# A change to a kernel

A Trainium2 kernel in raw Bass. Each change is traced through the code before it is run; then its result is given, and at the end why.

## The inputs

From the reference program:

~~~python
D_MODEL = 1024
BATCH = 1
SEQ = 256
DEPTH = 2
GRID_W = 64
Q_BLOCK = 128
HEAD_DIM = 64
ROPE_THETA = 10000.0
EPS = 1e-6
NEG_INF = -1e30
A_HEADS = 8
A_KV_HEADS = 2
B_HEADS = 8
B_BRANCHES = ((128, 1), (512, 4), (2048, 16))
NUM_BUCKETS = 32
REL_MAX_DISTANCE = 1024
C_HEADS = 16
C_Q_RANK = 256
C_KV_RANK = 128
C_NOPE_DIM = 64
C_ROPE_DIM = 32
C_V_DIM = 64
D_FF = 4 * D_MODEL
A_Q_W = A_HEADS * HEAD_DIM
A_KV_W = A_KV_HEADS * HEAD_DIM
B_W = B_HEADS * HEAD_DIM
AB_IN_W = A_Q_W + 2 * A_KV_W + 3 * B_W
AB_OUT_IN = A_Q_W + B_W
C_DOWN_W = C_Q_RANK + C_KV_RANK + C_ROPE_DIM
C_QK_DIM = C_NOPE_DIM + C_ROPE_DIM
C_OUT_IN = C_HEADS * C_V_DIM
N_EVEN = (DEPTH + 1) // 2
N_ODD = DEPTH // 2
N_MIXERS = 4
RMS_EPS = 1e-6
D_FF_2 = ((8 * D_MODEL // 3 + 255) // 256) * 256
DA_HEAD_DIM = 64
DA_HEADS = D_MODEL // (2 * DA_HEAD_DIM)
DA_QBLOCK = 128
RT_HEADS = 4
RT_KEY_DIM = D_MODEL // RT_HEADS
RT_VAL_DIM = 2 * RT_KEY_DIM
RT_CHUNK = 128
SG_WIDTH = 3 * D_MODEL
SG_GROUPS = 8
def setup_inputs(seed=0):
    out = dict(first_inputs(seed))
    for name, value in second_inputs(seed + 1).items():
        if name != "x":
            out[name + "_2"] = value
    return out
def setup_inputs(seed=0):
    import zlib
    import numpy as np
    out = dict(_drawn_inputs(seed))
    spreads = {}
    factors = {'norm_mix_g': 4.603,
     'a_q_norm_g': 8.0,
     'a_k_norm_g': 8.0,
     'c_q_norm_g': 8.0,
     'c_kv_norm_g': 4.633,
     'ffn1_norm_2': 3.913,
     'ffn2_norm_2': 5.488,
     'da_q_gain_2': 7.313,
     'da_k_gain_2': 7.709,
     'da_subln_2': 10.739,
     'rt_subln_2': 58.045}
    for name, (base, spread) in spreads.items():
        noise = np.random.default_rng([zlib.crc32(name.encode()), seed]).standard_normal(out[name].shape)
        drawn = base * np.exp(spread * noise) if base else spread * noise
        out[name] = __import__('jax').numpy.asarray(drawn.astype(out[name].dtype))
    for name, factor in factors.items():
        out[name] = (out[name] * factor).astype(out[name].dtype)
    return out
~~~

## The kernel

This version passes the check below. Parts that the changes do not touch are left out, as marked.

~~~python
from contextlib import ExitStack
import math
import numpy as np
import concourse.bass as bass
from concourse import mybir
F32 = mybir.dt.float32
F32R = mybir.dt.float32r
BF16 = mybir.dt.bfloat16
ALU = mybir.AluOpType
ACT = mybir.ActivationFunctionType
AX_X = mybir.AxisListType.X
P = 128
# ... lines 13 to 16 left out
SLAB = 2048
IN_W = SLAB // KC
OUT_K = SLAB // D
RAW = 6
SPLIT = 3
# ... lines 22 to 24 left out
HD = 64
A_HEADS, B_HEADS, C_HEADS, DA_HEADS, RT_HEADS = 8, 8, 16, 8, 4
C_NOPE, C_ROPE, C_RANK = 64, 32, 256
# ... lines 28 to 44 left out
FIRST = {}
# ... lines 46 to 85 left out
C_ALL = C_DEC + RT_HEADS * TB * T
KR_TAB = 4 * T + T + P
G_AQ, G_AK, G_CQ, G_CKV, G_DQ, G_DK, G_SUB, G_RT = 0, 1, 2, 4, 5, 6, 7, 8
G_ALL = G_RT + RT_HEADS * RT_DV // P
def after(static, i, step):
    return static if i is None else i * step + static
def program(nc, weights, x, gains, columns, consts, rel_bias, lam, rope_gain, scratch, out):
    with ExitStack() as ctx:
# ... lines 94 to 97 left out
        raw = sb("raw", [P, RAW, SLAB])
        whi = sb("whi", [P, SPLIT, SLAB], F32R)
        wlo = sb("wlo", [P, SPLIT, SLAB], F32R)
# ... lines 101 to 138 left out
        decay = tabs[:, 0:RT_HEADS * TB * T].rearrange("p (h n) -> p h n", h=RT_HEADS)
# ... lines 140 to 142 left out
        raw_loaded = [sem(f"raw_loaded{k}") for k in range(RAW)]
        hi_ready = sem("hi_ready")
        lo_ready = sem("lo_ready")
# ... lines 146 to 165 left out
        def S(name):
            if name not in SEMS:
                SEMS[name] = sem(name)
            return SEMS[name]
        def W(part, n, k, lo, hi, width=IN_W):
            return part[:, n % SPLIT, k * width + lo:k * width + hi]
        def first_high(act, part):
            half = slice(part * SLAB // 2, (part + 1) * SLAB // 2)
            if part == 0:
                act.wait_ge(S("first_half"), 16)
            else:
                act.wait_ge(raw_loaded[0], 16)
            nc.scalar.copy(whi[:, 0, half], raw[:, 0, half]).then_inc(S("first_half") if part == 0 else hi_ready, 1)
        def first_low(dve, part):
            half = slice(part * SLAB // 2, (part + 1) * SLAB // 2)
            if part == 0:
                dve.wait_ge(S("first_half"), 17)
            else:
                dve.wait_ge(hi_ready, 1)
            nc.vector.tensor_tensor(wlo[:, 0, half], raw[:, 0, half], whi[:, 0, half].bitcast(F32),
                                    ALU.subtract).then_inc(S("first_half") if part == 0 else lo_ready, 1)
        def split_high(act, m, i=None):
            act.wait_ge(raw_loaded[m % RAW], after(16 * (m // RAW + 1), i, 16))
            if m >= SPLIT:
                act.wait_ge(slab_used, after(m - SPLIT + 1, i, RAW))
            nc.scalar.copy(whi[:, m % SPLIT, :], raw[:, m % RAW, :]).then_inc(hi_ready, 1)
        def split_low(dve, m, i=None):
            dve.wait_ge(hi_ready, after(m + 1, i, RAW))
            nc.vector.tensor_tensor(wlo[:, m % SPLIT, :], raw[:, m % RAW, :],
                                    whi[:, m % SPLIT, :].bitcast(F32),
                                    ALU.subtract).then_inc(lo_ready, 1)
        def split_low_half(dve, m, part):
            if part == 0:
                dve.wait_ge(hi_ready, m + 1)
            half = slice(part * SLAB // 2, (part + 1) * SLAB // 2)
# ... lines 201 to 206 stand in the diff
            return nc.tensor.matmul(out_ap, sl, mh, start=False, stop=last)
        def project_features(n, bank, blocks=(0, 1)):
            for j in blocks:
                for k in range(KC):
                    mm = three(bank[:, j * T:(j + 1) * T],
                               W(whi, n, k, j * P, (j + 1) * P), W(wlo, n, k, j * P, (j + 1) * P),
                               xh[:, k, :], xl[:, k, :], k == 0, k == KC - 1)
            return mm
        def high_side(n, bank, j):
            for k in range(KC):
                for side in (xh, xl):
                    nc.tensor.matmul(bank[:, j * T:(j + 1) * T], W(whi, n, k, j * P, (j + 1) * P), side[:, k, :],
                                     start=k == 0 and side is xh, stop=False)
        def low_side(n, bank, j):
            for k in range(KC):
                mm = nc.tensor.matmul(bank[:, j * T:(j + 1) * T], W(wlo, n, k, j * P, (j + 1) * P), xh[:, k, :],
                                      start=False, stop=k == KC - 1)
            return mm
        def project_wide(n, banks, blocks=(0, 1)):
            for j in blocks:
                bank = banks[j]
                for k0 in range(0, KC, 2):
                    for k in (k0, k0 + 1):
                        mm = nc.tensor.matmul(bank, W(whi, n, k, j * P, (j + 1) * P),
                                              xhl[:, k, :, :].rearrange("p a n -> p (a n)"), start=k == 0, stop=False)
                    for k in (k0, k0 + 1):
                        mm = nc.tensor.matmul(bank[:, 0:T], W(wlo, n, k, j * P, (j + 1) * P), xh[:, k, :],
                                              start=False, stop=k == KC - 1)
            return mm
        def project_tokens(n, bank, lo=0, hi=IN_W, blocks=range(TB)):
            w = hi - lo
            for t in blocks:
                for k in range(KC):
                    mm = three(bank[:, t * w:(t + 1) * w],
                               xh[:, k, t * P:(t + 1) * P], xl[:, k, t * P:(t + 1) * P],
                               W(whi, n, k, lo, hi), W(wlo, n, k, lo, hi), k == 0, k == KC - 1)
            return mm
        def project_out(n, fh, fl, first=False, last=False, blocks=range(TB), halves=range(2),
                        rows=range(OUT_K)):
            for t in blocks:
                for k in rows:
                    for half in halves:
                        sl = slice(half * 512, half * 512 + 512)
                        mm = three(accs[:, 2 * t + half, :],
                                   fh(k)[:, t * P:(t + 1) * P], fl(k)[:, t * P:(t + 1) * P],
                                   W(whi, n, k, sl.start, sl.stop, D),
                                   W(wlo, n, k, sl.start, sl.stop, D),
                                   first and k == 0, last and k == OUT_K - 1)
            return mm
        def last_slabs(pe, n, f0, f1, q, ready=None, between=None, begun=False):
            if not begun:
                pe.wait_ge(lo_ready, n + 1)
# ... lines 259 to 262 left out
            pe.wait_ge(lo_ready, n + 2)
# ... lines 264 to 278 left out
        def first_tokens(pe, n, q, bank):
            def part(t, first, low):
                for k in range(first, first + 4):
# ... lines 282 to 285 left out
                    else:
                        nc.tensor.matmul(dst, xh[:, k, t * P:(t + 1) * P], W(whi, n, k, 0, T), start=k == 0,
                                         stop=False)
                        nc.tensor.matmul(dst, xh[:, k, t * P:(t + 1) * P], W(wlo, n, k, 0, T), start=False,
                                         stop=False)
                return mm if low else None
            pe.wait_ge(lo_ready, n + 1)
# ... lines 293 to 309 left out
        def first_block(pe, bank):
            def part(t, first, sides):
                for k in range(first, first + 4):
                    act, weight = (xl if sides == "lh" else xh), (wlo if sides == "hl" else whi)
# ... lines 314 to 331 left out
            pe.wait_ge(lo_ready, 1)
# ... lines 333 to 340 left out
        def second_slab(pe, n, bank):
            for t in range(TB):
# ... lines 343 to 347 left out
                pe.wait_ge(lo_ready, n + 1)
                for k in range(KC):
                    mm = nc.tensor.matmul(dst, xh[:, k, t * P:(t + 1) * P], W(wlo, n, k, 0, T), start=False,
                                          stop=k == KC - 1)
            return mm
        def first_wide(pe, n, q):
            def part(first, low):
                for j in range(2):
                    bank = accs[:, j, 0:T]
                    for k in range(first, first + 4):
# ... lines 358 to 360 left out
                        else:
                            nc.tensor.matmul(bank, W(whi, n, k, j * P, (j + 1) * P), xh[:, k, :],
                                             start=k == 0, stop=False)
                            nc.tensor.matmul(bank, W(wlo, n, k, j * P, (j + 1) * P), xh[:, k, :],
                                             start=False, stop=False)
                return mm if low else None
            pe.wait_ge(lo_ready, n + 1)
# ... lines 368 to 377 left out
            pe.wait_ge(lo_ready, n + 2)
# ... lines 379 to 426 left out
        def first_side(act, parts):
            for b in parts:
                t, c0 = b // 2, 4 * (b % 2)
                act.wait_ge(turned, b + 1)
                for c in range(4):
                    ins = nc.scalar.activation(xh[:, c0 + c, t * P:(t + 1) * P], up[b][:, c * P:(c + 1) * P],
                                               ACT.Copy, scale=first_cols[:, c0 + c:c0 + c + 1])
# ... lines 434 to 451 left out
        def raw_scalar(act, q, s, n):
            if q == 0:
# ... lines 454 to 459 left out
                split_high(act, n + 1)
                for t in range(TB):
                    act.wait_ge(x_loaded[t], 16)
                act.sem_inc(h_ready, len(PIECES))
# ... lines 464 to 470 left out
            split_high(act, n + 1)
# ... lines 472 to 496 left out
        def half_bias(dve, s):
            dve.wait_ge(sum_ready, tick(s, 1))
            nc.vector.tensor_scalar(half_sum[:, :], ssq[:, 1:2], 1.0 / D, EPS, ALU.mult, ALU.add
                                    ).then_inc(half_ready, 1)
        def raw_stats(dve, s):
            half_bias(dve, s)
            dve.wait_ge(sum_ready, tick(s, 2))
            nc.vector.tensor_scalar(mean_eps[:, s % 2, 0:1], ssq[:, 0:1], 1.0 / D, EPS, ALU.mult, ALU.add
                                    ).then_inc(half_ready, 1)
            dve.wait_ge(half_ready, STATS[s] + 2)
            nc.vector.scalar_tensor_tensor(mean_eps[:, s % 2, 1:2], ssq[:, 2:3], 1.0 / D, half_sum[:, :],
                                           ALU.mult, ALU.add).then_inc(half_ready, 1)
        def final_stats(dve):
# ... lines 510 to 515 left out
            nc.vector.scalar_tensor_tensor(half_sum[:, :], final_ssq[:, 1:2], 1.0 / D, final_eps[:, 1:2],
                                           ALU.mult, ALU.add).then_inc(half_ready, 1)
            nc.vector.scalar_tensor_tensor(mean_eps[:, second, 0:1], final_ssq[:, 0:1], 1.0 / D, final_eps[:, 0:1],
                                           ALU.mult, ALU.add).then_inc(half_ready, 1)
            dve.wait_ge(half_ready, STATS[FINAL_Q + 1] + 2)
            nc.vector.scalar_tensor_tensor(mean_eps[:, second, 1:2], final_ssq[:, 2:3], 1.0 / D, half_sum[:, :],
                                           ALU.mult, ALU.add).then_inc(half_ready, 1)
# ... lines 523 to 547 left out
        def norm_vector(dve, q, s, n, u=None, factor=1.0):
            if q == 0:
# ... lines 550 to 555 left out
                dve.sem_inc(xn_ready, len(PIECES))
                split_low(dve, n + 1)
                raw_stats(dve, s)
                return
            split_low(dve, n)
# ... lines 561 to 572 left out
            if q in TOKEN_Q:
                split_low(dve, n + 1)
                take_low(dve, q, (3,))
            else:
                take_low(dve, q, (3,))
                split_low(dve, n + 1)
# ... lines 579 to 583 left out
        def add_piece(dve, u, p, n, factor):
# ... lines 585 to 594 left out
            if u in SCALED:
                dve.wait_ge(S("scale_ready"), SCALES.index(SCALED[u]) + 1)
                factor = scale_out[:, SCALED[u] % 2, t:t + 1]
            nc.vector.scalar_tensor_tensor(
                h[:, t, lo:hi], accs[:, 2 * t + lo // 512:2 * t + hi // 512, :].rearrange("p a n -> p (a n)"),
                factor, h[:, t, lo:hi], ALU.mult, ALU.add).then_inc(h_ready, 1)
# ... lines 601 to 613 left out
        def feed(name, kind):
# ... lines 615 to 623 left out
            return order, ins, RAW // (ins + 1)
        def run_feed(eng, name, kind, step):
            order, ins, per = feed(name, kind)
            turns = (len(order) - 4) // RAW
            for s in order[:2]:
                step(eng, name, kind, s, None, per)
            with eng.Fori(0, turns) as i:
                for s in order[2:2 + RAW]:
                    step(eng, name, kind, s, i, per)
            for s in order[2 + turns * RAW:]:
                step(eng, name, kind, s, None, per)
        def run_feed_tensor(pe, name, kind, q, q_next):
# ... lines 636 to 639 left out
            turns = (len(order) - 4) // RAW
            for s in order[2:2 + RAW]:
                feed_tensor(pe, name, kind, s, None, per)
            with pe.Fori(1, turns) as i:
                for s in order[2:2 + RAW]:
                    feed_tensor(pe, name, kind, s, i, per)
            for s in order[2 + turns * RAW:-2]:
# ... lines 647 to 659 left out
        def feed_tensor(pe, name, kind, s, i, per):
            what, g, j, n = s
            pe.wait_ge(lo_ready, after(n + 1, i, RAW))
# ... lines 663 to 678 left out
        def feed_scalar(act, name, kind, s, i, per):
            what, g, j, n = s
            if ahead(n, name, kind, 1):
                split_high(act, n + 2, i)
# ... lines 683 to 690 left out
            if kind == "mlp":
                act.wait_ge(slab_used, after(n + 1, i, RAW))
                nc.scalar.copy(flat2(slot), first_parts if begin else sum_parts(g == 1)[1]).then_inc(S("feed_side"), 1)
            elif j == 0:
                act.wait_ge(slab_used, after(n + 1, i, RAW))
                nc.scalar.copy(flat2(slot), first_parts if begin else sum_parts(0)[1]).then_inc(S("feed_side"), 1)
            else:
                act.wait_ge(S("feed_sum"), after(SUMS[name] + 3 * g + 2, i, 3 * per))
                nc.scalar.activation(slot, slot, ACT.Silu).then_inc(S("feed_act"), 1)
                act.wait_ge(slab_used, after(n + 1, i, RAW))
# ... lines 701 to 705 left out
        def feed_vector(dve, name, kind, s, i, per):
            what, g, j, n = s
            if ahead(n, name, kind, 2):
                split_low(dve, n + 2, i)
# ... lines 710 to 717 left out
            def whole(part, second):
                if begin:
                    dve.sem_inc(S("feed_sum"), 1)
                else:
                    nc.vector.tensor_tensor(flat2(part), sum_parts(second)[0], flat2(part), ALU.add
# ... lines 723 to 780 left out
        def kind_bank(kind):
            s = KINDS.index(kind)
# ... lines 783 to 798 left out
        def ab_tensor(pe):
            def piece(s, j):
                n = n_ab + s
                if j == 0:
                    if s in (3, 4):
                        pe.wait_ge(hi_ready, n + 1)
                    else:
                        pe.wait_ge(lo_ready, n + 1)
# ... lines 807 to 815 left out
                if s in (3, 4) and j == 0:
                    high_side(n, ab_bank(s), 0)
                    pe.wait_ge(lo_ready, n + 1)
# ... lines 819 to 855 left out
            def turn(u):
# ... lines 857 to 889 left out
            pe.wait_ge(lo_ready, n_ab + 3)
# ... lines 891 to 898 left out
            turn(0)
            for c in range(1, 6):
                scores(c)
                turn(2 * c - 1)
# ... lines 903 to 907 left out
                turn(2 * c)
            scores(6)
            turn(11)
            pe.wait_ge(lo_ready, n_abo + 1)
# ... lines 912 to 917 left out
            turn(12)
            scores(7)
            turn(13)
            pe.wait_ge(lo_ready, n_abo + 2)
# ... lines 922 to 924 left out
            turn(14)
            out_piece(1, blocks=(1,), halves=(0,))
            turn(15)
# ... lines 928 to 932 left out
        def ab_scalar(act):
            def high(s):
                split_high(act, n_ab + s)
# ... lines 936 to 941 left out
            def root(i):
                act.wait_ge(S("ab_sums"), i + 1)
                act.wait_ge(S("scale_ready"), SCALES.index("ab_eps") + 1)
                g = GROUPS[KINDS[i]]
                for t in range(TB):
                    ins = nc.scalar.activation(std8[:, i % 2, g * t:g * t + g], sums8[:, i % 2, g * t:g * t + g],
                                               ACT.Sqrt, bias=eps_ab[:, t:t + 1], scale=1.0 / HD)
# ... lines 949 to 953 left out
            def v_copy(s, dst, lo):
                act.wait_ge(slab_used, n_ab + s + 1)
                act.wait_ge(rstd_ready, ROOTS[0] + 1)
                for t in range(TB):
                    ins = nc.scalar.activation(dst[:, t, :], ab_bank(s)[:, t * T + lo:(t + 1) * T], ACT.Copy,
                                               scale=rstd[:, t:t + 1])
                ins.then_inc(S("ab_v"), 1)
            def exps(u):
# ... lines 962 to 964 left out
                for b in range(TB):
                    dst = prob4[:, u % 4, b * T:(b + 1) * T]
                    src = dst if u >= A_HEADS else head_bank(u)[:, b * T:(b + 1) * T]
                    nc.scalar.activation(dst, src, ACT.Exp, bias=nmx[:, u % 4, b:b + 1], scale=HD ** -0.5,
# ... lines 969 to 1017 left out
        def ab_vector(dve):
            def low(s):
                split_low(dve, n_ab + s)
            def sums(i):
# ... lines 1022 to 1024 left out
                nc.vector.tensor_reduce(sums8[:, i % 2, 0:TB * g],
                                        square_tok[:, 0:TB * g * HD].rearrange("p (g n) -> p g n", n=HD),
                                        AX_X, ALU.add).then_inc(S("ab_sums"), 1)
            def normed(i):
# ... lines 1029 to 1034 left out
                scale = rstd8[:, i % 2, 0:TB * g].rearrange("p (t h) -> p t h", t=TB).unsqueeze(3).broadcast_to(
                    [P, TB, g, HD])
                nc.vector.tensor_tensor(unit, by_head(kind_bank(kind)), scale, ALU.mult).then_inc(S("ab_normed"), 1)
            def roped(i):
# ... lines 1039 to 1055 left out
                nc.vector.tensor_tensor(flat, flat, flat_cross, ALU.add).then_inc(S("ab_roped"), 1)
# ... lines 1057 to 1064 left out
            def front(u):
# ... lines 1066 to 1070 left out
                else:
# ... lines 1072 to 1075 left out
                    for b in range(TB):
                        nc.vector.tensor_tensor_reduce(
                            prob4[:, u % 4, b * T:(b + 1) * T], head_bank(u)[:, b * T:(b + 1) * T],
                            toep[:, i, (1 - b) * P:(1 - b) * P + T], 1.0, -3.0e38, ALU.add, ALU.max,
# ... lines 1080 to 1115 left out
            for c in range(1, 8):
                front(2 * c)
                front(2 * c + 1)
                if c == 1:
                    dve.wait_ge(S("rope_ready"), 7)
                    nc.vector.tensor_tensor(roped_tok, roped_tok, cross_tok, ALU.add).then_inc(S("ab_roped"), 1)
                if c in (1, 2, 4, 5):
                    plain((1, 2, 4, 5).index(c))
# ... lines 1124 to 1134 left out
        def table_vector(dve):
            dve.wait_ge(S("rel_table"), 1)
            nc.vector.scalar_tensor_tensor(tab_sb[:, :], up[3][:, :], 8.0, cnt_sb[:, :],
                                           ALU.mult, ALU.add).then_inc(S("rel_sum"), 1)
# ... lines 1139 to 1153 left out
        def c_tensor(pe):
# ... lines 1155 to 1160 left out
            def queries(w, bank):
                n = n_c + (2 if w < 4 else 4)
                for m in range(2):
                    j = 2 * (w % 4) + m
                    for k in range(2):
                        mm = three(bank[:, m * T:(m + 1) * T], W(whi, n, k, j * P, (j + 1) * P, D),
                                   W(wlo, n, k, j * P, (j + 1) * P, D), cqh[:, k, :], cql[:, k, :], k == 0, k == 1)
                return mm
            def keys(w, bank):
                n = n_c + 3
                for m in range(2):
                    j = 2 * w + m
                    mm = three(bank[:, m * T:(m + 1) * T], whi[:, n % SPLIT, j * P:(j + 1) * P],
                               wlo[:, n % SPLIT, j * P:(j + 1) * P], ckh, ckl, True, True)
                return mm
            def vals(t, hf, bank):
                n = n_c + 3
                sl = slice(1024 + hf * 512, 1536 + hf * 512)
                return three(bank, ckh[:, t * P:(t + 1) * P], ckl[:, t * P:(t + 1) * P],
                             whi[:, n % SPLIT, sl], wlo[:, n % SPLIT, sl], True, True)
# ... lines 1181 to 1193 left out
            def turn(u):
# ... lines 1195 to 1219 left out
            pe.wait_ge(lo_ready, n_c + 2)
# ... lines 1221 to 1224 left out
            pe.wait_ge(lo_ready, n_c + 3)
# ... lines 1226 to 1233 left out
            pe.wait_ge(lo_ready, n_c + 4)
# ... lines 1235 to 1248 left out
            turn(0)
            scores(1)
            turn(1)
            pe.wait_ge(S("c_low_half"), 1)
            pe.wait_ge(lo_ready, n_c + 5)
# ... lines 1254 to 1256 left out
            turn(2)
            scores(2)
            turn(3)
# ... lines 1260 to 1263 left out
            turn(4)
            scores(3)
            turn(5)
# ... lines 1267 to 1272 left out
            turn(6)
            scores(4)
            turn(7)
            pe.wait_ge(S("c_low_half"), 2)
            pe.wait_ge(lo_ready, n_co + 1)
# ... lines 1278 to 1283 left out
            turn(8)
            scores(5)
            turn(9)
# ... lines 1287 to 1290 left out
            turn(10)
            scores(6)
            turn(11)
            pe.wait_ge(lo_ready, n_co + 2)
# ... lines 1295 to 1298 left out
            turn(12)
            scores(7)
            turn(13)
# ... lines 1302 to 1304 left out
            turn(14)
            pe.wait_ge(lo_ready, n_co + 3)
            pe.wait_ge(S("att_o_low"), C_BASE // 2 + 6)
            out_piece(2, 0, 0)
            turn(15)
# ... lines 1310 to 1314 left out
        def c_scalar(act):
            def gained(dst, src, column):
                return nc.scalar.activation(dst, src, ACT.Copy, scale=cols[:, column:column + 1])
            def root(i):
                act.wait_ge(S("c_sq"), i + 1)
                for t in range(TB):
                    ins = nc.scalar.activation(std8[:, i, t:t + 1], c_sums[:, i, t:t + 1], ACT.Sqrt,
                                               bias=eps_ab[:, t:t + 1], scale=1.0 / (C_RANK if i else P))
# ... lines 1323 to 1335 left out
            def exps(u):
# ... lines 1337 to 1339 left out
                for b in range(TB):
                    nc.scalar.activation(prob4[:, u % 4, b * T:(b + 1) * T], head_bank(u)[:, b * T:(b + 1) * T],
                                         ACT.Exp, bias=nmx[:, u % 4, b:b + 1], scale=scale_c[:, b:b + 1],
# ... lines 1343 to 1350 left out
            split_high(act, n_c + 2)
# ... lines 1352 to 1354 left out
            split_high(act, n_c + 3)
# ... lines 1356 to 1364 left out
            act.wait_ge(S("scale_ready"), SCALES.index("c_eps") + 1)
            root(0)
            split_high(act, n_c + 4)
# ... lines 1368 to 1395 left out
            split_high(act, n_co)
# ... lines 1397 to 1402 left out
            split_high(act, n_co + 1)
            for c in range(4, 8):
# ... lines 1405 to 1409 left out
                if c in (4, 6):
                    split_high(act, n_co + c // 2)
            turned_copy(15)
            o_high(7)
            split_high(act, n_co + 4)
# ... lines 1415 to 1423 left out
        def c_vector(dve):
# ... lines 1425 to 1463 left out
            split_low(dve, n_c + 2)
# ... lines 1465 to 1470 left out
            split_low(dve, n_c + 3)
# ... lines 1472 to 1477 left out
            for t in range(TB):
                cos_part, sin_part = (kr_terms[:, t, k * C_ROPE:(k + 1) * C_ROPE].unsqueeze(1).broadcast_to(
                    [P, 4, C_ROPE]) for k in range(2))
                nc.vector.tensor_tensor(ckv_tok[:, t, P:T].rearrange("p (r n) -> p r n", r=4), cos_part, sin_part,
                                        ALU.add)
# ... lines 1483 to 1537 left out
            split_low(dve, n_co + 1)
            for c in range(5, 8):
# ... lines 1540 to 1544 left out
                if c != 6:
                    split_low(dve, n_co + (2 if c == 5 else 3))
# ... lines 1547 to 1586 left out
        def da_tensor(pe):
            def qk_part(p, part, t):
                s = 3 * p + part
                if t == 0:
                    pe.wait_ge(lo_ready, n_d + s + 1)
# ... lines 1592 to 1596 left out
                for k in range(4):
                    mm = three(qk_rows(t), xh[:, 4 * part + k, t * P:(t + 1) * P],
                               xl[:, 4 * part + k, t * P:(t + 1) * P],
                               W(whi, n_d + s, k, 0, 512, 512), W(wlo, n_d + s, k, 0, 512, 512),
# ... lines 1601 to 1605 left out
            def v_part(p, t):
                s = 3 * p + 2
                if t == 0:
                    pe.wait_ge(lo_ready, n_d + s + 1)
# ... lines 1610 to 1704 left out
            pe.wait_ge(lo_ready, n_do + 1)
# ... lines 1706 to 1715 left out
            pe.wait_ge(lo_ready, n_do + 2)
# ... lines 1717 to 1727 left out
        def da_scalar(act):
            def high(s):
                split_high(act, n_d + s)
            def v_copy(p):
# ... lines 1732 to 1735 left out
                for t in range(TB):
                    ins = nc.scalar.activation(vd[:, p % 2, t, :], v_bank[:, t * T:(t + 1) * T], ACT.Copy,
                                               scale=rstd[:, t:t + 1])
# ... lines 1739 to 1747 left out
            def root(p, t):
                act.wait_ge(S("d_sums"), 2 * p + t + 1)
                act.wait_ge(S("scale_ready"), SCALES.index("eps") + 1)
                nc.scalar.activation(std8[:, t, :], ssum8[:, t, :], ACT.Sqrt, bias=eps_raw[:, t:t + 1],
                                     scale=1.0 / HD).then_inc(S("d_std"), 1)
            def take(kind, p):
                act.wait_ge(S("d_qk_turned"), qk(kind, p) + 1)
                g = G_DQ if kind == "q" else G_DK
                nc.scalar.activation(qkd[kind][:, 2 * (p % 2):2 * (p % 2) + 2, :].rearrange("p c n -> p (c n)"),
                                     qk_bank[kind], ACT.Copy, scale=cols[:, g:g + 1]).then_inc(S("d_taken"), 1)
            def exps(u):
                act.wait_ge(S("d_neg_max"), u + 1)
                for m in range(2):
                    for b in range(TB):
                        piece = probd[:, u % 2, m, span(b)]
                        at = 2 * (u % 2) + m
                        nc.scalar.activation(piece, piece, ACT.Exp, bias=nmx[:, at, b:b + 1], scale=HD ** -0.5,
# ... lines 1765 to 1776 left out
            def o_high(r):
                act.wait_ge(S("d_o_turned"), r + 1)
                nc.scalar.activation(o_high_of(r), o_turned_bank(r)[:, :].rearrange("p (c n) -> p c n", c=2),
                                     ACT.Copy, scale=ls[:, 4:5]).then_inc(S("d_o_high"), 1)
# ... lines 1781 to 1832 left out
        def da_vector(dve):
            def low(s):
                split_low(dve, n_d + s)
            def sums(p, t):
                dve.wait_ge(S("d_sq"), 2 * p + t + 1)
                nc.vector.tensor_reduce(ssum8[:, t, :], sq_tok[:, t, :].rearrange("p (g n) -> p g n", n=HD),
                                        AX_X, ALU.add).then_inc(S("d_sums"), 1)
# ... lines 1840 to 1849 left out
            def biased(u):
# ... lines 1851 to 1853 left out
                for m in range(2):
                    dve.wait_ge(S("d_scores"), 2 * u + m + 1)
                    for b in range(TB):
                        nc.vector.tensor_tensor_reduce(
                            probd[:, u % 2, m, span(b)], score_banks[m][:, span(b)], slope_dist[:, u % 2, span(b)],
                            1.0, -3.0e38, ALU.add, ALU.max, mx[:, 2 * (u % 2) + m, b:b + 1]
# ... lines 1860 to 1864 left out
            def combined(u):
# ... lines 1866 to 1874 left out
                for b in range(TB):
                    first = probd[:, u % 2, 0, span(b)]
                    nc.vector.scalar_tensor_tensor(first, probd[:, u % 2, 1, span(b)], rlam[:, u % 2, b:b + 1],
                                                   first, ALU.mult, ALU.add).then_inc(S("d_probs"), 1)
            def o_mean(r):
                dve.wait_ge(S("d_o_sq"), r + 1)
                nc.vector.tensor_reduce(osum[:, :], oq_tok.rearrange("p (g n) -> p g n", n=P), AX_X, ALU.add
# ... lines 1882 to 1884 left out
                nc.vector.scalar_tensor_tensor(omean[:, :], osum[:, :], 1.0 / P,
                                               oeps[:, r % 2, :, :].rearrange("p t h -> p (t h)"),
                                               ALU.mult, ALU.add).then_inc(S("d_o_mean"), 1)
# ... lines 1888 to 1939 left out
            biased(7)
            o_low(2)
            combined(7)
            low(14)
            low(15)
            o_mean(3)
            o_normed(3)
            o_low(3)
        def lambda_scalar(act):
            act.wait_ge(S("lam_sums"), 2)
            nc.scalar.activation(ls[:, 2:4], ls[:, 0:2], ACT.Exp).then_inc(S("lam_exp"), 1)
        def lambda_sums(dve):
            dve.wait_ge(lam_loaded, 16)
            for k in range(2):
                nc.vector.tensor_tensor_reduce(sub_rstd[:, k * HD:(k + 1) * HD], lamb[:, 2 * k * HD:(2 * k + 1) * HD],
                                               lamb[:, (2 * k + 1) * HD:(2 * k + 2) * HD], 1.0, 0.0,
                                               ALU.mult, ALU.add, ls[:, k:k + 1]).then_inc(S("lam_sums"), 1)
            nc.vector.tensor_scalar(ls[:, 4:5], cols[:, G_SUB:G_SUB + 1], 1.0 - LAM_INIT, None,
                                    ALU.mult).then_inc(S("lam_step"), 1)
        def lambda_vector(dve):
            dve.wait_ge(S("lam_exp"), 1)
            nc.vector.tensor_tensor(ls[:, 5:6], ls[:, 3:4], ls[:, 2:3], ALU.subtract).then_inc(S("lam_step"), 1)
            dve.wait_ge(S("lam_step"), 2)
            nc.vector.tensor_scalar(ls[:, 3:4], ls[:, 5:6], -LAM_INIT, None, ALU.add).then_inc(S("lam_step"), 1)
            dve.wait_ge(S("lam_step"), 3)
        n_r = FIRST["rt_in"]
        n_ro = FIRST["rt_out"]
        RT_SLABS = 6
        q_rt, k_rt = big[:, 0:2 * T], big[:, 2 * T:4 * T]
        att_rt = hid
        def side_view(tile):
            return tile.rearrange("p (c n) -> p c n", c=2)
        v_rt, gate_rt = (big[:, at * T:(at + 8) * T].rearrange("p (s t n) -> p s t n", s=2, t=TB) for at in (4, 12))
        on_rt = big[:, 20 * T:36 * T].rearrange("p (u t n) -> p u t n", u=RT_HEADS, t=TB)
        rt_junk = xn[:, 0:4 * T].rearrange("p (t n) -> p t n", t=TB)
# ... lines 1975 to 1980 stand in the diff
        def pair_sides(j):
            both = accs[:, 0:2, :] if j in (0, 1, 3) else accs[:, 2:4, :]
            return both[:, :, 0:T], both[:, :, T:2 * T]
        def rt_high(c):
            return hidh[:, (c % 14) // 2, c % 2, :] if c % 14 < 6 else xh[:, c - 6, :]
        def rt_low(c):
            return hidl[:, (c % 14) // 2, c % 2, :] if c % 14 < 6 else xl[:, c - 6, :]
        def rt_features(s):
            return (lambda k: rt_high(2 * s + k)), (lambda k: rt_low(2 * s + k))
        def pair_bank(p):
            return up[1] if p < 3 or p % 2 else up[0]
        def rt_tensor(pe):
            def bank_free(u, j):
                if j == 0 and u >= 1:
                    pe.wait_ge(S("rt_added"), 2 * u)
                if j == 2 and u >= 1:
                    pe.wait_ge(S("rt_gates"), 2 * u)
                if j == 3:
                    pe.wait_ge(S("rt_v"), u + 1)
                if j == 4:
                    pe.wait_ge(S("rt_added"), 2 * u + 1)
            def tokens_part(n, s, t, bank, rows):
                for k in rows:
                    mm = three(bank, xh[:, 4 * s + k, t * P:(t + 1) * P], xl[:, 4 * s + k, t * P:(t + 1) * P],
                               W(whi, n, k, 0, 512, 512), W(wlo, n, k, 0, 512, 512),
                               s == 0 and k == 0, s == 1 and k == 3)
                return mm
            def half_slab(m, half_):
                n, u, j = n_r + m, m // RT_SLABS, m % RT_SLABS
                if half_ == 0:
                    pe.wait_ge(lo_ready, n + 1)
                    bank_free(u, j)
                if j in (2, 3):
                    mm = project_wide(n, pair_of(j), (half_,))
                else:
# ... lines 2016 to 2018 left out
            def first_half_rows(q):
                n, banks = n_r, pair_of(0)
                pe.wait_ge(lo_ready, n + 1)
# ... lines 2022 to 2062 left out
            for m in range(RT_HEADS * RT_SLABS):
                u, j = m // RT_SLABS, m % RT_SLABS
                if m == 0:
                    first_half_rows(8)
                else:
# ... lines 2068 to 2072 left out
                    if m in (8, 9, 14):
                        turn_pair((8, 9, 14).index(m))
                    half_slab(m, 1)
            for s in range(6):
                n = n_ro + s
                pe.wait_ge(lo_ready, n + 1)
                pe.wait_ge(S("r_low"), s + 1)
                project_out(n, *rt_features(s), first=s == 0, blocks=(0,))
                if s == 0:
                    pe.wait_ge(S("rt_gates"), 2 * RT_HEADS)
# ... lines 2083 to 2085 left out
            pe.wait_ge(S("r_low"), 7)
            last_slabs(pe, n_ro + 6, rt_features(6), rt_features(7), 9,
                       ready=lambda: pe.wait_ge(S("r_low"), RT_PAIRS))
        def rt_scalar(act):
            def stats(u):
                act.wait_ge(S("r_values"), u + 1)
                for t in range(TB):
                    ins = nc.scalar.activation(rt_junk[:, t, :], up[2 + t], ACT.Square, accum_out=rt_sums[:, t:t + 1])
                ins.then_inc(S("r_sq"), 1)
                if u == 0:
                    act.wait_ge(S("scale_ready"), SCALES.index("r_eps") + 1)
                act.wait_ge(S("r_sq"), u + 1)
                if u >= 1:
                    act.wait_ge(S("r_rstd"), u)
                for t in range(TB):
                    ins = nc.scalar.activation(std8[:, 0, t:t + 1], rt_sums[:, t:t + 1], ACT.Sqrt,
                                               bias=eps_raw[:, t:t + 1], scale=1.0 / RT_DV)
                ins.then_inc(S("r_std"), 1)
            def high_pair(p):
                act.wait_ge(S("r_turned"), p + 1)
                if p == RT_PAIRS - 1:
                    act.wait_ge(slab_used, n_ro + 1)
                for c in range(2):
                    ins = nc.scalar.activation(rt_high(2 * p + c), pair_bank(p)[:, c * T:(c + 1) * T], ACT.Copy,
                                               scale=cols[:, G_RT + 2 * p + c:G_RT + 2 * p + c + 1])
                ins.then_inc(S("r_high"), 1)
            def gates(u):
                act.wait_ge(slab_used, n_r + RT_SLABS * (u + 1))
                if u == 0:
                    act.wait_ge(rstd_ready, ROOTS[9] + 1)
                if u >= 2:
                    act.wait_ge(S("r_gated"), u - 1)
                for t in range(TB):
                    nc.scalar.activation(gate_rt[:, u % 2, t, :], pair_of(4)[t], ACT.Silu, scale=rstd[:, t:t + 1]
                                         ).then_inc(S("rt_gates"), 1)
# ... lines 2121 to 2127 stand in the diff
                    stats(u - 1)
                if j in (2, 3):
                    act.wait_ge(slab_used, n_r + m + 1)
                    if u >= 1:
                        act.wait_ge(S("r_scores"), u)
                    nc.scalar.copy(side_view((q_rt, k_rt)[j - 2]), pair_sides(j)[1]).then_inc(S("rt_copied"), 1)
                if j == 4:
                    bring_table(ACT.Silu)
                if m in (8, 9, 14):
                    high_pair((8, 9, 14).index(m))
            gates(RT_HEADS - 1)
            stats(RT_HEADS - 1)
            for s in range(5):
                split_high(act, n_ro + s + 2)
                high_pair(s + 3)
            split_high(act, n_ro + 7)
            split_high(act, n_ro + 8)
        def rt_vector(dve):
            def decayed(u):
                dve.wait_ge(S("r_scores"), u + 1)
                if u >= 2:
                    dve.wait_ge(S("r_values"), u - 1)
                for sl in (slice(0, T), slice(T + P, 2 * T)):
                    ins = nc.vector.tensor_tensor(att_rt[:, u % 2, sl], up[0][:, sl], decay[:, u, sl], ALU.mult)
                ins.then_inc(S("r_decayed"), 1)
            def gated(u):
                dve.wait_ge(S("r_std"), u + 1)
                nc.vector.reciprocal(rstd8[:, 0, 0:TB], std8[:, 0, 0:TB]).then_inc(S("r_rstd"), 1)
                dve.wait_ge(S("r_rstd"), u + 1)
                dve.wait_ge(S("rt_gates"), 2 * u + 2)
                for t in range(TB):
                    ins = nc.vector.scalar_tensor_tensor(on_rt[:, u, t, :], up[2 + t], rstd8[:, 0, t:t + 1],
                                                         gate_rt[:, u % 2, t, :], ALU.mult, ALU.mult)
                ins.then_inc(S("r_gated"), 1)
            def low_pair(p):
                dve.wait_ge(S("r_high"), p + 1)
                for c in range(2):
                    ins = nc.vector.scalar_tensor_tensor(rt_low(2 * p + c), pair_bank(p)[:, c * T:(c + 1) * T],
                                                         cols[:, G_RT + 2 * p + c:G_RT + 2 * p + c + 1],
                                                         rt_high(2 * p + c).bitcast(F32), ALU.mult, ALU.subtract)
                ins.then_inc(S("r_low"), 1)
            raw_root(dve, 9)
            dve.wait_ge(half_ready, STATS[9] + 3)
            nc.vector.tensor_scalar(eps_raw[:, :], mean_eps[:, 1, :], EPS, None, ALU.mult
                                    ).then_inc(S("scale_ready"), 1)
            nc.vector.reciprocal(rt_square[:, :], mean_eps[:, 1, :]).then_inc(S("r_square"), 1)
            dve.wait_ge(S("r_square"), 1)
# ... lines 2175 to 2181 stand in the diff
                    dve.wait_ge(slab_used, n_r + m + 1)
                    if u >= 2:
                        dve.wait_ge(S("r_values"), u - 1)
                    for t in range(TB):
                        ins = nc.vector.tensor_scalar(v_rt[:, u % 2, t, :], pair_of(0)[t], rt_square[:, t:t + 1],
                                                      None, ALU.mult)
                    ins.then_inc(S("rt_v"), 1)
                if j in (2, 3):
                    added = side_view((q_rt, k_rt)[j - 2])
                    dve.wait_ge(S("rt_copied"), 2 * u + j - 1)
                    nc.vector.tensor_tensor(added, pair_sides(j)[0], added, ALU.add).then_inc(S("rt_added"), 1)
                if j == 4:
                    decayed(u)
                if m in (8, 9, 14):
                    low_pair((8, 9, 14).index(m))
            gated(RT_HEADS - 1)
            for s in range(5):
                split_low(dve, n_ro + s + 2)
                low_pair(s + 3)
            split_low(dve, n_ro + 7)
        def features(c):
            return (lambda k: xh[:, c + k, :]), (lambda k: xl[:, c + k, :])
        block = ctx.enter_context(nc.Block())
        @block.sync
        def _(sp):
            sp.dma_start(h[:, 0, :], x[0, 0:P, :]).then_inc(x_loaded[0], 16)
            sp.dma_start(raw[:, 0, 0:SLAB // 2], weights[0][:, 0:SLAB // 2]).then_inc(S("first_half"), 16)
            sp.dma_start(h[:, 1, :], x[0, P:T, :]).then_inc(x_loaded[1], 16)
            sp.dma_start(raw[:, 0, SLAB // 2:SLAB], weights[0][:, SLAB // 2:SLAB]).then_inc(raw_loaded[0], 16)
            for n in range(1, RAW):
                sp.dma_start(raw[:, n, :], weights[n]).then_inc(raw_loaded[n], 16)
            turns = SLABS // RAW - 1
            with sp.Fori(0, turns) as i:
                for j in range(RAW):
                    sp.wait_ge(lo_ready, i * RAW + (j + 1))
                    sp.dma_start(raw[:, j, :], weights[bass.ds(i * RAW + (RAW + j), 1), :, :].rearrange(
                        "a p n -> p (a n)")).then_inc(raw_loaded[j], 16)
            for n in range((turns + 1) * RAW, SLABS):
                sp.wait_ge(lo_ready, n - RAW + 1)
                sp.dma_start(raw[:, n % RAW, :], weights[n]).then_inc(raw_loaded[n % RAW], 16)
            END_PIECES = PIECES[0:2] + ((1, 512, 768), (1, 768, D))
            for p, (t, lo, hi) in enumerate(END_PIECES):
# ... lines 2224 to 2227 left out
        def _(pool):
# ... lines 2229 to 2260 left out
            pool.wait_ge(S("rel_stored"), 16)
            diagonals = bass.AP(scratch.tensor, P - 1, [[B_HEADS * REL - 1, P], [REL, B_HEADS], [1, WIN]])
            pool.dma_start(toep, diagonals).then_inc(S("rel_read"), 16)
            pool.dma_start(tabs[:, 2 * T:C_DEC - C_TAB], consts[:, C_TAB + 2 * T:C_DEC]).then_inc(tabs_loaded, 16)
            for q in range(1, 10):
                pool.wait_ge(xn_ready, 3 * q)
                s = q if q < FINAL_Q else q + 1
                pool.dma_start(gain[:, :], gains[s:s + 1, :].broadcast_to([P, D])).then_inc(gain_loaded, 16)
                if q == 2:
                    c_pool(pool)
                if q == FINAL_Q:
                    pool.wait_ge(S("feed_hidden_low"), FED["mlp1"] + 1)
                    pool.dma_start(final_gain, gains[4:5, :].broadcast_to([P, D])).then_inc(S("final_gain"), 16)
                    pool.wait_ge(S("final_gain"), 16)
                    pool.wait_ge(gain_loaded, 16 * q)
                    nc.gpsimd.tensor_tensor(gain[:, :], gain[:, :], final_gain, ALU.mult
                                            ).then_inc(S("gains_joined"), 1)
                    pool.wait_ge(xn_ready, 3 * q + 2)
                    nc.gpsimd.tensor_tensor(h_gained[:, 0, :], h[:, 0, :], final_gain, ALU.mult
                                            ).then_inc(S("final_first"), 1)
                    pool.wait_ge(S("final_first"), 1)
                    pool.wait_ge(S("final_second"), 2)
                    pool.wait_ge(S("final_rstd"), 1)
                    pool.wait_ge(xn_ready, 3 * q + 3)
                    pool.wait_ge(sum_ready, tick(FINAL_Q, 2))
                    for t, lo, hi in PIECES:
                        nc.gpsimd.tensor_scalar(h[:, t, lo:hi], h_gained[:, t, lo:hi], final_rstd[:, t:t + 1], None,
                                                ALU.mult).then_inc(h_ready, 1)
                if q == 5:
                    pool.wait_ge(tabs_loaded, 16)
                    for u in range(DA_HEADS):
                        if u >= 2:
                            pool.wait_ge(S("d_biased"), 4 * (u - 1))
                        nc.gpsimd.tensor_scalar(slope_dist[:, u % 2, :], dist, 8.0 * 2.0 ** (-8.0 * (u + 1) / DA_HEADS),
                                                None, ALU.mult).then_inc(S("d_slope"), 1)
# ... lines 2296 to 2301 stand in the diff
            act.wait_ge(filled, 2)
            bring_table(ACT.Sqrt)
            act.wait_ge(x_loaded[0], 16)
            act.dma_start(tabs[:, 0:T], consts[:, C_TAB:C_TAB + T]).then_inc(S("rope_loaded"), 16)
            raw_scalar(act, 0, 0, FIRST["ab_in"])
            ab_scalar(act)
            norm_scalar(act, 1, 1, FIRST["mlp0"])
            run_feed(act, "mlp0", "mlp", feed_scalar)
            norm_scalar(act, 2, 2, FIRST["c_in"])
            c_scalar(act)
            norm_scalar(act, 3, 3, FIRST["mlp1"])
            run_feed(act, "mlp1", "mlp", feed_scalar)
            norm_scalar(act, FINAL_Q, FINAL_Q, FIRST["swi0"])
            run_feed(act, "swi0", "swi", feed_scalar)
            norm_scalar(act, 5, 6, FIRST["da_in"])
            da_scalar(act)
            norm_scalar(act, 6, 7, FIRST["swi1"])
            run_feed(act, "swi1", "swi", feed_scalar)
            norm_scalar(act, 7, 8, FIRST["swi2"])
            run_feed(act, "swi2", "swi", feed_scalar)
            norm_scalar(act, 8, 9, FIRST["rt_in"])
            rt_scalar(act)
            norm_scalar(act, 9, 10, FIRST["swi3"])
            run_feed(act, "swi3", "swi", feed_scalar)
        @block.vector
        def _(dve):
            norm_vector(dve, 0, 0, FIRST["ab_in"])
            ab_vector(dve)
            dve.wait_ge(cols_loaded, 16)
            dve.wait_ge(tabs_loaded, 16)
            norm_vector(dve, 1, 1, FIRST["mlp0"], 0)
            run_feed(dve, "mlp0", "mlp", feed_vector)
            norm_vector(dve, 2, 2, FIRST["c_in"], 1)
            c_vector(dve)
            norm_vector(dve, 3, 3, FIRST["mlp1"], 2)
# ... lines 2337 to 2351 left out
            for k, lo in enumerate((512, 768)):
                if k == 0:
                    dve.wait_ge(slab_used, SLABS)
                nc.vector.scalar_tensor_tensor(h[:, 1, lo:lo + 256], accs[:, 3, lo - 512:lo - 256],
                                               scale_out[:, SCALED[9] % 2, 1:2],
                                               h[:, 1, lo:lo + 256], ALU.mult, ALU.add).then_inc(h_ready, 1)
# ... lines 2358 to 2388 left out
def constants():
# ... lines 2390 to 2408 left out
    turn = np.arange(HD)
    signed = np.where(turn < HD // 2, -1.0, 1.0)
    for k, table in enumerate([np.cos(ang)[:, turn % 32], np.sin(ang)[:, turn % 32] * signed]):
        c[:, C_TAB + k * P:C_TAB + (k + 1) * P] = table.reshape(TB, P, HD).transpose(1, 0, 2).reshape(P, TB * HD)
    turn = np.arange(C_ROPE)
    cosc = np.cos(angc)[:, turn % 16]
    sinc = np.sin(angc)[:, turn % 16] * np.where(turn < C_ROPE // 2, -1.0, 1.0)
    ones = np.ones((T, C_NOPE))
    for k, table in enumerate([[ones, cosc, sinc], [cosc, sinc, ones]]):
# ... lines 2418 to 2420 left out
    for b in range(TB):
# ... lines 2422 to 2426 left out
        for hd in range(RT_HEADS):
# ... lines 2428 to 2447 left out
def pack(i):
# ... lines 2449 to 2484 left out
    for hd in range(RT_HEADS):
# ... lines 2486 to 2518 left out
~~~

## The check

Each version is built for the chip and then run in the instruction-level simulator with its race detector on. The run must end, and the outputs must be finite and agree with the reference within bounds. A version can fail by a data race, a semaphore race, a deadlock, NaN or inf, wrong values, a read of memory that it has not written, or a refusal by the build. The simulator fills memory that was never written with NaN and refuses most reads of bytes that still belong to an earlier tile. The race detector takes semaphore waits and drains, with what follows from them, as order. Queue order serves between TensorE's matmuls and transposes, except in the row-tile case below; on another engine it does not order a compute instruction's write after an earlier compute instruction's read, whatever the distance. It also counts as data races, when nothing orders them, two engines on one PSUM bank and 32-partition quadrant, reads included; two matmuls from different row tiles of one tiling mode into one bank and quadrant; and two Pool instructions in which different Q7 cores both read or both write the same 16 partitions, the cores being counted from each operand's start partition. A wait on an engine's compute instruction covers its earlier compute instructions. Most reads of SBUF or PSUM bytes last written under another tensor's name are refused, padding included.

## Change 1, to the kernel above

~~~diff
--- before.py
+++ after.py
@@ -201,6 +201,17 @@
             nc.vector.tensor_tensor(wlo[:, m % SPLIT, half], raw[:, m % RAW, half],
                                     whi[:, m % SPLIT, half].bitcast(F32),
                                     ALU.subtract).then_inc(S("c_low_half") if part == 0 else lo_ready, 1)
+        def split_negative(act, m):
+            split_high(act, m)
+            nc.scalar.activation(wlo[:, m % SPLIT, :], raw[:, m % RAW, :], ACT.Copy, scale=-1.0
+                                 ).then_inc(S("negative_ready"), 1)
+        def sum_low(pool, m, turn):
+            pool.wait_ge(S("negative_ready"), turn + 1)
+            pool.dma_start(wlo[:, m % SPLIT, :].bitcast(F32), raw[:, m % RAW, :], accum_op=ALU.add
+                           ).then_inc(S(f"low_summed{turn % 2}"), 16)
+        def take_sum(dve, turn):
+            dve.wait_ge(S(f"low_summed{turn % 2}"), 16 * (turn // 2 + 1))
+            dve.sem_inc(lo_ready, 1)
         def three(out_ap, sh, sl, mh, ml, first, last):
             nc.tensor.matmul(out_ap, sh, mh, start=first, stop=False)
             nc.tensor.matmul(out_ap, sh, ml, start=False, stop=False)
@@ -1975,6 +1986,7 @@
         rt_square = sb("rt_square", [P, TB])
         rt_sums = sb("rt_sums", [P, TB])
         RT_PAIRS = 2 * RT_HEADS
+        SUMMED = [m for m in range(RT_HEADS * RT_SLABS) if m % RT_SLABS in (2, 3)]
         def pair_of(j):
             first = 0 if j in (0, 1, 3) else 2
             return accs[:, first, :], accs[:, first + 1, :]
@@ -2121,7 +2133,10 @@
             raw_root_scalar(act, 9)
             for m in range(RT_HEADS * RT_SLABS):
                 u, j = m // RT_SLABS, m % RT_SLABS
-                split_high(act, n_r + m + 2)
+                if m + 2 in SUMMED:
+                    split_negative(act, n_r + m + 2)
+                else:
+                    split_high(act, n_r + m + 2)
                 if j == 0 and u >= 1:
                     gates(u - 1)
                 if j == 1 and u >= 1:
@@ -2175,7 +2190,10 @@
             dve.wait_ge(S("decay_loaded"), 16)
             for m in range(RT_HEADS * RT_SLABS):
                 u, j = m // RT_SLABS, m % RT_SLABS
-                split_low(dve, n_r + m + 2)
+                if m + 2 in SUMMED:
+                    take_sum(dve, SUMMED.index(m + 2))
+                else:
+                    split_low(dve, n_r + m + 2)
                 if j == 1:
                     if u >= 1:
                         gated(u - 1)
@@ -2296,6 +2314,8 @@
                 if q == 6:
                     pool.wait_ge(S("d_slope"), DA_HEADS)
                     pool.dma_start(tabs[:, :], consts[:, C_DEC:C_ALL]).then_inc(S("decay_loaded"), 16)
+            for turn, m in enumerate(SUMMED):
+                sum_low(pool, n_r + m, turn)
         @block.scalar
         def _(act):
             act.dma_start(first_in[:, :], columns[:, G_ALL:G_ALL + KC + P]).then_inc(mats_loaded, 16)
~~~

### Trace

1. The hunks in order.
- Hunk 1 adds `split_negative` (ACT writes `whi`, then `wlo` from `raw` with scale -1, semaphore `negative_ready`), `sum_low` (Pool DMA adds `raw` into `wlo`, semaphores `low_summed0/1`) and `take_sum` (DVE wait, then `sem_inc(lo_ready, 1)`).
- Hunk 2 adds `SUMMED`, the slabs with `m % 6` in (2, 3).
- Hunk 3 swaps ACT's `split_high` for `split_negative` on those slabs.
- Hunk 4 swaps DVE's `split_low` for `take_sum` on them.
- Hunk 5 adds the Pool loop after the `q` loop.

2. Indices. `SUMMED` is 2, 3, 8, 9, 14, 15, 20, 21, so turns run 0 to 7. ACT and DVE both test `m + 2 in SUMMED`. They take turn 0 at m=0, turn 1 at m=1, turn 2 at m=6 and turn 7 at m=19. The Pool loop enumerates the same eight. At m=22 and 23 the slabs are 24 and 25, which are not in the list. The counts agree.

3. Values. Is -raw + raw zero? The ACT output is `wlo`, declared F32R like `whi`, and the code already relies on the copy into `whi` rounding. The write therefore leaves -hi. The DMA adds the fp32 `raw`, leaving raw - hi, the same quantity `split_low` computes. The bitcast to F32 keeps source and destination dtypes equal. The low part reaches the matmul without a rounding write, but it is itself only a small correction. Whether the builder objects to an F32R operand last written by a DMA is not shown.

4. Legality of the accumulate. The Trainium skill's DMA page allows per-element accumulation only on the GpSimd path, and this is `pool.dma_start`. Both sides are [128, 2048] fp32 in SBUF, with contiguous 8192-byte rows, and each element is named once. No PSUM operand occurs. This closes.

5. Reuse of `wlo`. For slab 8 (relative to `n_r`), `split_high` first waits for `slab_used` at `n_r + 6`. PE has then finished slab 5, which held the same slot of three. The ACT write of `wlo` follows on the same engine. PE itself had waited for slab 5's `lo_ready`, so the old DVE write is ordered too. For slab 5, DVE writes the slot that the turn 0 DMA filled. It comes after `hi_ready` for slab 5, which follows `slab_used` for slab 2, which follows DVE's wait on the DMA. Closed in both directions.

6. Reads of `raw` and the accumulate's neighbours. Pool waits `negative_ready` at turn + 1, attached to the second ACT instruction, so both ACT accesses are done. SP refills a `raw` slot only on `lo_ready`. For a summed slab that count comes after DVE has seen 16 full increments, so the DMA's read of `raw` is over. PE's access to `wlo` stands behind the same count.

7. Could two DMAs share a `low_summed` semaphore in flight? Turns 0 and 2 use `low_summed0`. Turn 2 is issued after ACT handles slab 8, which needs `slab_used` at `n_r + 6`, so PE passed slab 2's `lo_ready` and DVE passed its wait for 16. Turns 1 and 3 (slabs 3 and 9) follow likewise, as do turns 5 and 7 (slabs 15 and 21). The waits are 16, 32, 48 and 64 on each semaphore, each met by one DMA.

8. Pool placement and deadlock. The `q` loop ends at q=9 with `xn_ready` at 27, which is norms 0 to 8 complete. Norm 8 precedes `rt_vector`, so Pool reaches turn 0 without needing a summed slab. Inside the loop ACT's split at step m needs PE progress only up to slab m-1, as before, and DVE needs Pool. No cycle is seen.

9. The mixed sources of `lo_ready`. Before the change, each increment in this loop was attached to a DVE `tensor_tensor`. Now some come from a bare `sem_inc`. Can one land before the attached increment of an earlier `split_low`?
- Turn 0: slab 1's `split_low` comes earlier, in the norm. `rt_vector` later issues a reciprocal with `r_square` and executes `dve.wait_ge(S("r_square"), 1)`, which covers it. Closed.
- Turn 1: the increment before it is turn 0's `sem_inc`, with no split outstanding. Closed.

10. Turn 2, DVE at m=5 and m=6. At m=5 DVE issues `split_low(dve, n_r + 7)`, whose completion should raise `lo_ready` to `n_r + 8`. With j=5 nothing printed follows it. At m=6 `take_sum` waits `low_summed0` at 32 and then increments.
- That wait is met through Pool from ACT's slab 8 work, which depends on PE having used slab 5.
- Slab 7's DVE subtraction needs `hi_ready` from ACT's slab 7 copy and is otherwise independent of ACT's slab 8 instructions. Nothing in the chain for `low_summed0` waits on that subtraction.

11. Consequence. The skill's PSUM page says a sequencer-only increment can fire while an earlier engine instruction is still in flight, so it is no completion signal for that instruction. If `sem_inc` is of that kind, `lo_ready` can reach `n_r + 8` from the turn 2 increment with slab 7's `wlo` unfinished. PE's wait `lo_ready >= n_r + 8`, meant for slab 7, can be met by either increment, and SP's refill wait on slab 7's `raw` slot likewise.

12. Does the same pattern recur? Turn 4 (slab 14, DVE m=12) follows `split_low` of slab 13 at m=11, again with j=5 and nothing after it. Turn 6 (slab 20, m=18) follows slab 19 at m=17. The odd turns follow `take_sum` directly on `lo_ready`. The printed `dve.sem_inc(S("feed_sum"), 1)` counts on a different semaphore from the neighbouring split, so it does not settle this ordering.

13. Counter-question. The check says a wait on an engine's compute instruction covers its earlier compute instructions. If a bare `sem_inc` counts as such an instruction and waits for the DVE pipe, turns 2, 4 and 6 are ordered and the version stands. In time, the ACT copy, negation and accumulating DMA probably outlast a 2048-element subtraction, so wrong numbers would be rare. A race detector looks at order, not duration.

14. Weighing. Slot reuse, the parity semaphores, the accumulate and the Pool placement all close. The exposed place is the bare increment of `lo_ready` at turn 2, behind an unfinished attached increment of the same semaphore. The forecast is a semaphore race there. A pass is a real possibility if the increment is modelled as following earlier DVE work, and a builder objection to the DMA-written F32R operand is the lesser risk.

Verdict before the run: it fails with a semaphore race (chance of passing: 45 in 100).

### Result

The version failed with a semaphore race.

~~~text
SemaphoreRace: DVE (I-3684) increments semaphore 107:lo_ready from 209 to 210 and is not ordered after SP (I-11465)'s wait for it >= 209, which can be met by DVE (I-3682) (incremented it to 209) and also by this update: on hardware the wait may pass after either.
~~~

## Trying a fix

Steps 10 and 11 found this fault. With `n_r` at 201, I-3682 is likely slab 208's `split_low`, raising `lo_ready` to 209, and I-3684 is turn 2's bare `sem_inc` to 210. `take_sum` must first wait for the preceding slab's count, which also covers turns 4 and 6.

~~~diff
--- before.py
+++ after.py
@@ -210,6 +210,7 @@
             pool.dma_start(wlo[:, m % SPLIT, :].bitcast(F32), raw[:, m % RAW, :], accum_op=ALU.add
                            ).then_inc(S(f"low_summed{turn % 2}"), 16)
-        def take_sum(dve, turn):
+        def take_sum(dve, m, turn):
             dve.wait_ge(S(f"low_summed{turn % 2}"), 16 * (turn // 2 + 1))
+            dve.wait_ge(lo_ready, m)
             dve.sem_inc(lo_ready, 1)
         def three(out_ap, sh, sl, mh, ml, first, last):
@@ -2192,5 +2193,5 @@
                 u, j = m // RT_SLABS, m % RT_SLABS
                 if m + 2 in SUMMED:
-                    take_sum(dve, SUMMED.index(m + 2))
+                    take_sum(dve, n_r + m + 2, SUMMED.index(m + 2))
                 else:
                     split_low(dve, n_r + m + 2)
~~~

For absolute slab m, all earlier slabs bring `lo_ready` to exactly m, so turn 2 waits for 209 before it raises the count to 210. The increment is then ordered after the one that SP's wait counts. The awaited subtraction does not depend on the new wait, so no deadlock arises. The remaining risk is a second fault hidden by the first, in the accumulating DMA, its values or a later increment after a bare one; it looks small. Chance of passing: 83 in 100.

The patched version passed the check.

The pass confirms that the added wait orders turn 2's increment; it was not run on a chip. The value 201 for `n_r` rests on left-out lines. "must first wait" is too strong: a drain before `sem_inc` also gives order. The patch cures the fault and keeps the Pool accumulate. At odd turns the wait is already met. No run tested turns 4 and 6 alone.

## Why change 1 failed

An increment that a `wait_ge` did not count is safe when it is ordered after that wait or after the increments that the wait counted. The Trainium skill's PSUM page gives the reason here: a sequencer-only increment waits for dispatch of earlier engine instructions, not their completion. In the passing original, every increment in this loop was attached to a DVE subtraction. On a chip, PE could read unfinished `wlo`, or SP could overwrite `raw` under the subtraction.

The trace in hindsight. The forecast was right, and steps 10 and 11 decided it. Step 9 holds in clearing turn 0 through `r_square`. Step 13 left open whether `sem_inc` follows earlier DVE work; the message settles that, for this check, it does not. The patched version's pass settles step 3's doubt about the DMA-written F32R operand for this check, though not for a chip, and shows no deadlock there, as step 8 expected.

To carry over. When an engine-attached increment is replaced by a bare `sem_inc` on the same semaphore, check each wait that does not count the bare increment. The bare increment is safe when it is ordered after that `wait_ge`, or after the completion of the increments that it counts, for example by a wait on them or a drain. A wait on a DMA whose chain does not depend on those increments gives no such order.
